# A change to a kernel

A Trainium2 kernel in raw Bass. Each change is traced through the code before it is run; then its result is given, and at the end why.

## The inputs

From the reference program:

~~~python
D_MODEL = 1024
BATCH = 1
SEQ = 256
DEPTH = 2
DEC_BATCH = 8
DEC_SEQ = 1
PAST_LEN = 2048
PAGE_SIZE = 128
D_MIX = D_MODEL
W_A = D_MIX // 2
RG_BLOCKS = 8
RG_BW = W_A // RG_BLOCKS
CONV_W = 4
RG_C = 8.0
W_B = D_MIX - W_A
HG_HEADS = 4
HG_DK = W_B // HG_HEADS
HG_DV = W_B // HG_HEADS
HK = HG_HEADS * HG_DK
HG_CHUNK = 64
D_IN = 2 * W_A + 2 * HK + 2 * W_B
D_FF = ((8 * D_MODEL // 3 + 255) // 256) * 256
N_EXPERTS = 8
TOP_K = 2
N_DENSE = (DEPTH + 1) // 2
N_MOE = DEPTH // 2
EPS = 1e-6
kernel_name = "hymba_style_rglru_hgrn2_moe_adaln_decode"
F32 = jnp.float32
_drawn_inputs = setup_inputs
def setup_inputs(seed: int = 0) -> dict:
    key = jax.random.key(seed)
    ks = iter(jax.random.split(key, 40))
    def nrm(shape, scale=1.0):
        return jax.random.normal(next(ks), shape, F32) * scale
    u = jax.random.uniform(next(ks), (DEPTH, W_A), F32, minval=0.9, maxval=0.999)
    s = u ** (1.0 / RG_C)
    rg_lambda = jnp.log(s) - jnp.log1p(-s)
    return {
        "x_prompt": nrm((BATCH, SEQ, D_MODEL)),
        "x_sample": nrm((DEC_BATCH, DEC_SEQ, D_MODEL)),
        "c_prompt": nrm((BATCH, D_MODEL)),
        "c_sample": nrm((DEC_BATCH, D_MODEL)),
        "state_rglru_h": nrm((DEPTH, DEC_BATCH, W_A)),
        "state_rglru_conv": nrm((DEPTH, DEC_BATCH, CONV_W - 1, W_A)),
        "state_hgrn": nrm((DEPTH, DEC_BATCH, HG_HEADS, HG_DK, HG_DV), 0.5),
        "mod_w": nrm((DEPTH, D_MODEL, 6 * D_MODEL), 0.5 * D_MODEL ** -0.5),
        "mod_b": nrm((DEPTH, 6 * D_MODEL), 0.02),
        "norm1_g": 1.0 + nrm((DEPTH, D_MODEL), 0.02),
        "norm2_g": 1.0 + nrm((DEPTH, D_MODEL), 0.02),
        "w_in": nrm((DEPTH, D_MODEL, D_IN), D_MODEL ** -0.5),
        "conv_w": nrm((DEPTH, CONV_W, W_A), CONV_W ** -0.5),
        "conv_b": nrm((DEPTH, W_A), 0.02),
        "rg_wa": nrm((DEPTH, RG_BLOCKS, RG_BW, RG_BW), RG_BW ** -0.5),
        "rg_ba": nrm((DEPTH, W_A), 0.02),
        "rg_wx": nrm((DEPTH, RG_BLOCKS, RG_BW, RG_BW), RG_BW ** -0.5),
        "rg_bx": nrm((DEPTH, W_A), 0.02),
        "rg_lambda": rg_lambda,
        "rg_out_g": 1.0 + nrm((DEPTH, W_A), 0.02),
        "hg_lb_logits": nrm((DEPTH, HK), 0.1),
        "hg_norm_g": 1.0 + nrm((DEPTH, W_B), 0.02),
        "w_out": nrm((DEPTH, D_MIX, D_MODEL), D_MIX ** -0.5),
        "ffn_w1": nrm((N_DENSE, D_MODEL, D_FF), D_MODEL ** -0.5),
        "ffn_w3": nrm((N_DENSE, D_MODEL, D_FF), D_MODEL ** -0.5),
        "ffn_w2": nrm((N_DENSE, D_FF, D_MODEL), D_FF ** -0.5),
        "router_w": nrm((N_MOE, D_MODEL, N_EXPERTS), D_MODEL ** -0.5),
        "moe_w1": nrm((N_MOE, N_EXPERTS, D_MODEL, D_FF), D_MODEL ** -0.5),
        "moe_w3": nrm((N_MOE, N_EXPERTS, D_MODEL, D_FF), D_MODEL ** -0.5),
        "moe_w2": nrm((N_MOE, N_EXPERTS, D_FF, D_MODEL), D_FF ** -0.5),
        "final_g": 1.0 + nrm((D_MODEL,), 0.02),
    }
def setup_inputs(seed=0):
    import zlib
    import numpy as np
    out = dict(_drawn_inputs(seed))
    spreads = {}
    factors = {'norm1_g': 2.754,
     'norm2_g': 4.389,
     'rg_ba': 8.0,
     'rg_bx': 6.847,
     'rg_out_g': 23.43,
     'hg_norm_g': 8.0,
     'final_g': 7.749}
    for name, (base, spread) in spreads.items():
        noise = np.random.default_rng([zlib.crc32(name.encode()), seed]).standard_normal(out[name].shape)
        drawn = base * np.exp(spread * noise) if base else spread * noise
        out[name] = __import__('jax').numpy.asarray(drawn.astype(out[name].dtype))
    for name, factor in factors.items():
        out[name] = (out[name] * factor).astype(out[name].dtype)
    return out
~~~

## The kernel

This version passes the check below. Parts that the changes do not touch are left out, as marked.

~~~python
import concourse.bass as bass
from concourse import mybir
from contextlib import ExitStack
D = 1024
T = 256
NS = 8
N = T + NS
P = 128
KC = D // P
L = 2
WA = 512
AC = WA // P
H = 4
U = 3072 // P
F = 2816
FC = F // P
NE = 8
CW = 4
EPS = 1e-6
COND = 1 + NS
LOT = 128
MAXLOTS = NE + 2 * N // (LOT + 1)
G = F // 256
R = 9
SLAB = 2048
LEVELS = 8
def trunk(nc, a, o):
# ... lines 28 to 30 left out
    ALU = mybir.AluOpType
    ACT = mybir.ActivationFunctionType
    AX = mybir.AxisListType
    ctx = ExitStack()
    with ctx:
        def sb(name, shape, dt=fp32):
            return ctx.enter_context(nc.sbuf_tensor(name, shape, dt))
        def sem(name):
            return ctx.enter_context(nc.semaphore(name))
        ring = sb("ring", [P, R, SLAB])
        xT = sb("xT", [P, KC, N])
        hT = sb("hT", [P, KC, N])
        par = sb("par", [P, 5 * P])
        modT = sb("modT", [P, L, 6 * KC, COND])
        uT = sb("uT", [P, U * N])
        mixed = nc.sbuf_base
        yT = sb("yT", [P, KC, N])
        AT = sb("AT", [P, 2, H, P])
        ATx = sb("ATx", [P, H, P])
        vtok = sb("vtok", [P, 2, H, P])
        S = sb("S", [P, NS * H, P])
# ... lines 52 to 59 left out
        ident = sb("ident", [P, P])
        ones = sb("ones", [P, P])
        mean = {w: sb(f"mean{w}", [P, P]) for w in (D, WA, P)}
        before = sb("before", [P, P])
        rtr = sb("rtr", [P, KC, NE])
        rs = sb("rs", [P, N])
        modA = sb("modA", [P, KC, COND])
        cond = sb("cond", [P, KC, COND])
# ... lines 68 to 72 left out
        outc = sb("outc", [P, 80])
        outr = [sb(f"outr{l}", [80, P]) for l in range(L)]
# ... lines 75 to 80 left out
        def split_at(name, n, offset, words):
            return [[nc.alloc_sbuf_tensor_at(f"{name}_{part}{i}", [P, words], f32r,
                                             offset=offset + 4 * words * (2 * i + x))
                     for i in range(n)] for x, part in enumerate(("hi", "lo"))]
# ... lines 85 to 88 left out
        ps = [ctx.enter_context(nc.psum_tensor(f"ps{i}", [P, 512], fp32)) for i in range(8)]
        u = uT[:, :].rearrange("p (c n) -> p c n", n=N)
        XA, GA, QB, FB, IB, GB = (u[:, 4 * i:4 * i + 4, :] for i in range(6))
        prow = uT[:, 0:5 * P].rearrange("p (t c) -> p t c", c=P)
        xrow = uT[:, 1024:1024 + 3 * D].rearrange("p (t c) -> p t c", c=D)
        modrow = uT[0:COND, 0:24 * P]
        yrow = xrow
        act = uT[:, 0:FC * N].rearrange("p (c n) -> p c n", n=N)
        h2tok = uT[:, 0:3 * D].rearrange("p (t c) -> p t c", c=D)
# ... lines 98 to 100 left out
        def lot(i):
            return ar[:, i * W4:(i + 1) * W4].rearrange("p (h n) -> p h n", n=N)
        xc, rg, ig, ag, mu, gt, g2 = (lot(i) for i in range(7))
        LD = [ar[:, 1024 * i:1024 * (i + 1)] for i in range(2)]
        LW = [ar[:, 2048 + 1024 * i:3072 + 1024 * i] for i in range(2)]
        keT = ar[:, 4096:5120].rearrange("p (t h d) -> p t h d", t=2, h=H)
# ... lines 107 to 117 left out
        sfin = ar[:, 5120:5632]
        MODB, G1, G2 = 0, 96, 112
        CWW, CB, BA, BX, LAM, OG, LBL, HG, FG, CP = 128, 160, 168, 176, 184, 192, 200, 208, 216, 224
        CS, SH, SCV = 256, 320, 384
        class Stream:
            def __init__(self):
                self.pos = self.n = 0
                self.loads = [0] * R
                self.user = [None] * R
            def take(self):
                s = self.pos % R
                before_, self.user[s] = self.user[s], self.n
                self.pos += 1
                self.n += 1
                self.loads[s] += 1
                return s, self.loads[s], before_
            def align(self):
                self.pos += -self.pos % R
        IT = 4 * R
        LS = 3 * G
        full = [sem(f"slot_full{i}") for i in range(R)]
        used = sem("slab_used")
        s_row = sem("param_rows_loaded")
        s_xrow = sem("x_rows_loaded")
# ... lines 142 to 152 left out
        s_mev = sem("mod_rows")
        s_mtr = sem("mod_transposed")
        s_mod = sem("mod_ready")
        s_sq = sem("squares_ready")
        s_ms = sem("mean_square_ready")
        s_rs = sem("rsqrt_ready")
# ... lines 159 to 167 left out
        s_tg = sem("gate_tanh")
# ... lines 169 to 190 left out
        s_sfs = sem("final_state_ready")
# ... lines 192 to 205 left out
        s_ocp = sem("vector_outputs_transposed")
        s_or = sem("vector_output_rows")
# ... lines 208 to 249 left out
            def __init__(self, eng, s, base=0):
                self.eng, self.s, self.n, self.base = eng, s, 0, base
            def __call__(self, ins):
                self.n += 1
                ins.then_inc(self.s, 1)
                self.eng.wait_ge(self.s, self.base + self.n)
        def wide(x, n):
            return x.unsqueeze(len(x.shape)).broadcast_to(list(x.shape) + [n])
        def slots(eng, i):
            def at(t):
                s = t % R
                per = len(range(s, LS, R))
                eng.wait_ge(full[s], i * (16 * per) + 16 * (LOADS[s] + t // R + 1))
                return ring[:, s, :]
            return at
        block = ctx.enter_context(nc.Block())
        @block.sync
        def _(sp):
            st = Stream()
            def load(src, base_used=None):
                s, _, prev = st.take()
                if prev is not None:
                    sp.wait_ge(used, prev + 1)
                w = src.shape[1] * src.shape[2]
                dst = ring[:, s, 0:w].rearrange("p (k n) -> p k n", k=src.shape[1])
                sp.dma_start(dst, src).then_inc(full[s], 16)
            for l in range(L):
                for g in range(24):
                    load(a["mod_w"][l].rearrange("(k p) n -> p k n", p=P)[:, :, g * 256:(g + 1) * 256])
            for l in range(L):
                for g in ORDER_SLABS:
                    load(a["w_in"][l].rearrange("(k p) n -> p k n", p=P)[:, :, g * 256:(g + 1) * 256])
                for g in range(4):
                    load(a["w_out"][l].rearrange("(k p) n -> p k n", p=P)[:, :, g * 256:(g + 1) * 256])
                if l == 0:
                    for g in range(G):
# ... lines 286 to 358 left out
        def _(pe):
            st = Stream()
            mm = nc.tensor.matmul
            def slab():
                s, n, _ = st.take()
                pe.wait_ge(full[s], 16 * n)
                return ring[:, s, :]
# ... lines 366 to 378 left out
                nc.tensor.transpose(b[:, T:N], xrow[0:NS, 2, c * P:(c + 1) * P], ident[0:NS, 0:NS])\
                    .then_inc(s_xTp, 1)
            pe.wait_ge(s_cond, 1)
            for l in range(L):
                for half in range(2):
                    for g in range(12):
                        n = 24 * l + 12 * half + g
                        w = slab()[:, 0:2048].rearrange("p (k n) -> p k n", k=KC)
                        if n >= 2:
                            pe.wait_ge(s_mev, n - 1)
                        for k in range(KC):
                            last = mm(ps[6 + g % 2][0:COND, 0:256], cond[:, k, :], w[:, k, :],
                                      start=(k == 0), stop=(k == KC - 1))
                        last.then_inc(used, 1)
                    pe.wait_ge(s_mev, 24 * l + 12 * half + 12)
                    if l or half:
                        pe.wait_ge(s_mod, 2 * l + half)
                    for c in range(24):
                        last = nc.tensor.transpose(ps[1][:, c * COND:(c + 1) * COND],
                                                   modrow[:, c * P:(c + 1) * P], ident[0:COND, 0:COND])
                    last.then_inc(s_mtr, 1)
            def mean_square(n, l):
                pe.wait_ge(s_sq, n)
                for k in range(KC):
                    last = mm(ps[0][:, 0:N], mean[D][:], yT[:, k, :], start=(k == 0), stop=(k == KC - 1))
                last.then_inc(s_ms, 1)
            def layer(l):
# ... lines 406 to 408 left out
                for grp in ORDER:
# ... lines 410 to 421 left out
                    if grp == 4:
# ... lines 423 to 430 left out
                        pe.wait_ge(s_gw, 64 * (l + 1))
                        for c in range(AC):
                            for w in range(2):
                                b = 4 + (2 * c + w) % 4
                                if c >= 2:
                                    pe.wait_ge(s_tg, 8 * l + 2 * c + w - 3)
                                mm(ps[b][:, 0:N], gw[:, w, c, :], xc[:, c, :], start=True, stop=True)\
                                    .then_inc(s_gp, 1)
                pe.wait_ge(s_u, U * (l + 1))
                pe.wait_ge(s_zs, l + 1)
                for c in range(AC):
                    last = mm(ps[7][:, 0:N], mean[WA][:], g2[:, c, :], start=(c == 0), stop=(c == AC - 1))
                last.then_inc(s_ms, 1)
                for v in range(LEVELS + 1):
                    pe.wait_ge(s_lw, (LEVELS + 1) * l + v + 1)
                    if v >= 2:
                        pe.wait_ge(s_lc, (LEVELS + 1) * l + v - 1)
                    lw = LW[v % 2].rearrange("p (h t) -> p h t", h=H)
                    if v == LEVELS:
# ... lines 450 to 457 left out
                                last = mm(ps[2 * (v % 2) + t][:, h * P:(h + 1) * P], kk, qq,
                                          start=True, stop=True)
                    last.then_inc(s_lp, 1)
                pe.wait_ge(s_ke, l + 1)
                for t in range(2):
                    for h in range(H):
                        last = nc.tensor.transpose(ps[4 + t][:, h * P:(h + 1) * P], ke[:, h, t * P:(t + 1) * P],
                                                   ident[:])
                last.then_inc(s_kp, 1)
                pe.wait_ge(s_lc, (LEVELS + 1) * (l + 1))
                for h in range(H):
                    b = ps[h // 2]
# ... lines 470 to 472 left out
                    last = mm(b[:, w + P:w + T], vtok[:, 1, h, :], AT[:, 1, h, :], start=False, stop=True)
                last.then_inc(s_op, 1)
                pe.wait_ge(s_keT, l + 1)
                for h in range(H):
                    for t in range(2):
                        last = mm(ps[6][:, h * P:(h + 1) * P], keT[:, t, h, :], vtok[:, t, h, :],
                                  start=(t == 0), stop=(t == 1))
                last.then_inc(s_sf, 1)
                for b in range(NS):
# ... lines 482 to 485 left out
                                  IB[:, h, T + b:T + b + 1].broadcast_to([P, P]), ident[:],
                                  start=True, stop=True)
                    last.then_inc(s_vb, 1)
                pe.wait_ge(s_vbd, NS * (l + 1))
                pe.wait_ge(s_keT, l + 1)
                for b in range(NS):
                    for h in range(H):
                        c = h * NS + b
                        last = mm(ps[4][:, c:c + 1], S[:, b * H + h, :], QB[:, h, T + b:T + b + 1],
                                  start=True, stop=True)
                last.then_inc(s_osp, 1)
                pe.wait_ge(s_os, l + 1)
                for h in range(H):
                    last = mm(ps[h][:, 0:N], mean[P][:], yT[:, AC + h, :], start=True, stop=True)
                last.then_inc(s_oms, 1)
                pe.wait_ge(s_y, l + 1)
                for g in range(4):
                    w = slab()[:, 0:2048].rearrange("p (k n) -> p k n", k=KC)
                    for m in range(2):
# ... lines 505 to 510 left out
                        if m == 0:
                            last.then_inc(s_wp, 1)
                    last.then_inc(used, 1)
                pe.wait_ge(s_oc, l + 1)
                nc.tensor.transpose(ps[6][0:80, 0:P], outc[:, :], ident[:]).then_inc(s_ocp, 1)
                mean_square(2 * l + 2, l)
                pe.wait_ge(s_h, 2 * l + 2)
            def dense():
                for g in range(G):
                    w1 = slab()[:, 0:2048].rearrange("p (k n) -> p k n", k=KC)
                    w3 = slab()[:, 0:2048].rearrange("p (k n) -> p k n", k=KC)
                    for m in range(2):
                        c = 2 * g + m
                        if c >= 3:
                            pe.wait_ge(s_fa, c - 2)
                        for x, w in enumerate((w1, w3)):
                            for k in range(KC):
                                last = mm(ps[c % 3 * 2 + x][:, 0:N], w[:, k, m * P:(m + 1) * P], hT[:, k, :],
                                          start=(k == 0), stop=(k == KC - 1))
                            if m == 0 and x == 1:
                                last.then_inc(s_fp, 1)
                            elif m == 1:
                                last.then_inc(used, 1)
                pe.wait_ge(s_fa, FC)
                for q in range(4):
                    if q >= 2:
                        pe.wait_ge(s_fx, 2 * q - 2)
                    for i, (k0, k1) in enumerate(DOWN):
                        w = slab()[:, 0:(k1 - k0) * 256].rearrange("p (k n) -> p k n", k=k1 - k0)
                        for m in range(2):
                            for k in range(k0, k1):
                                last = mm(ps[q % 2 * 2 + m][:, 0:N], w[:, k - k0, m * P:(m + 1) * P],
                                          act[:, k, :], start=(k == 0), stop=(k == FC - 1))
                            if i == 2 and m == 0:
                                last.then_inc(s_fd, 1)
                        last.then_inc(used, 1)
# ... lines 547 to 574 left out
            def gather(n, q):
                pe.wait_ge(s_sel, n + 1)
                for c in range(4 * q, 4 * q + 4):
                    for t in range(3):
                        last = mm(ps[7][:, c % 4 * P:c % 4 * P + P],
                                  h2tok[0:ROWS[t], t, c * P:(c + 1) * P], sel[0:ROWS[t], t, :],
                                  start=(t == 0), stop=(t == 2))
                last.then_inc(s_gth, 1)
            def turn_gates():
                for t in range(3):
                    last = nc.tensor.transpose(ps[7][:, t * P:t * P + ROWS[t]], gat[0:ROWS[t], t, :],
                                               ident[0:ROWS[t], 0:ROWS[t]])
                last.then_inc(s_gTp, 1)
            def products(out, x, xl, w, wl, start, stop):
                mm(out, x, w, start=start, stop=False)
                mm(out, x, wl, start=False, stop=False)
                return mm(out, xl, w, start=False, stop=stop)
# ... lines 592 to 675 left out
        def _(act_):
            A = nc.scalar.activation
            ch = Chain(act_, c_act)
            def rows(name, tile, r0, src, n):
                act_.dma_start(prow[r0:r0 + n, tile, :], src).then_inc(s_row, 16)
            def flat(x, names):
                return x.rearrange(names, p=P)
# ... lines 683 to 705 left out
            def gate_weights(l):
                for x, name in enumerate(("rg_wa", "rg_wx")):
                    for half in range(2):
                        src = a[name][l].rearrange("(c two) i j -> two i c j", two=2)[half]
                        act_.dma_start(gw[64 * half:64 * half + 64, x, :, 64 * half:64 * half + 64], src)\
                            .then_inc(s_gw, 16)
# ... lines 712 to 720 left out
            for c in range(KC):
                act_.wait_ge(s_xTp, c + 1)
                A(xT[:, c, :], ps[2 + c % 4][:, 0:N], ACT.Copy).then_inc(s_xT, 1)
            act_.wait_ge(s_dve0, 1)
            A(sm[:, 1, 0:8], sm[:, 0, 0:8], ACT.Exp, scale=-1.0)
            A(sm[:, 3, 0:8], sm[:, 2, 0:8], ACT.Exp).then_inc(s_act0, 1)
            for l in range(L):
                for half in range(2):
                    if l or half:
                        act_.wait_ge(s_mtr, 2 * l + half)
                    for g in range(12):
                        act_.wait_ge(used, 24 * l + 12 * half + g + 1)
                        A(modrow[:, g * 256:(g + 1) * 256], ps[6 + g % 2][0:COND, 0:256], ACT.Copy)\
                            .then_inc(s_mev, 1)
            def rsqrt(out, in_):
                ch(A(out, in_, ACT.Ln, bias=eps[:, 0:1]))
                return A(out, out, ACT.Exp, scale=-0.5)
            def norm(n):
                if n == 0:
                    act_.wait_ge(s_xT, KC)
                else:
                    act_.wait_ge(s_x, n)
                A(yT[:, :, :], xT[:, :, :], ACT.Square).then_inc(s_sq, 1)
            def layer(l):
# ... lines 745 to 751 left out
                for grp in ORDER:
                    for m in range(4):
                        if m % 2 == 0:
                            act_.wait_ge(s_up, (U // 2) * l + j // 2 + 1)
                        else:
                            act_.wait_ge(used, 48 + (12 + 4 + 34) * l + j // 2 + 1)
                        dst = xaP[:, m, CW - 1:] if grp == 0 else u[:, 4 * grp + m, :]
                        if grp == 0:
                            ch(A(u[:, m, T:N], ps[j % 4][:, T:N], ACT.Copy))
                            A(dst, ps[j % 4][:, 0:T], ACT.Copy).then_inc(s_u, 1)
                        else:
                            A(dst, ps[j % 4][:, 0:N], ACT.Copy).then_inc(s_u, 1)
# ... lines 764 to 773 left out
                    if grp == 4:
# ... lines 775 to 778 left out
                        for c in range(AC):
                            for w in range(2):
                                act_.wait_ge(s_gp, 8 * l + 2 * c + w + 1)
                                bias = sm[:, 4 + w, AC * l + c:AC * l + c + 1]
                                A((rg, ig)[w][:, c, :], ps[4 + (2 * c + w) % 4][:, 0:N], ACT.Tanh, bias=bias,
                                  scale=0.5).then_inc(s_tg, 1)
                        act_.wait_ge(s_rdy, l + 1)
                        for c in range(AC):
# ... lines 787 to 790 left out
                act_.wait_ge(s_gi, l + 1)
                A(gt, gt, ACT.Tanh, scale=0.7978845608028654).then_inc(s_tge, 1)
                act_.wait_ge(s_u, U * (l + 1))
                A(oT[:, :, :], GB, ACT.Tanh, scale=0.5).then_inc(s_tgb, 1)
                act_.wait_ge(s_m2, l + 1)
                A(mu, mu, ACT.Sqrt).then_inc(s_mu, 1)
                act_.wait_ge(s_ms, 3 * l + 2)
                rsqrt(rs[:, :], ps[7][:, 0:N]).then_inc(s_rs, 1)
                for v in range(1, LEVELS + 1):
                    act_.wait_ge(s_ld, LEVELS * l + v)
                    A(LD[v % 2], LD[v % 2], ACT.Exp).then_inc(s_le, 1)
                for h in range(H):
                    ins = A(ke[:, h, :], bT[:, h, :], ACT.Exp, scale=-1.0, bias=bT[:, h, T - 1:T])
                ins.then_inc(s_kx, 1)
                act_.wait_ge(s_kp, l + 1)
                ch(A(keT[:, 0], ps[4][:, :].rearrange("p (h e) -> p h e", h=H), ACT.Copy))
                A(keT[:, 1], ps[5][:, :].rearrange("p (h e) -> p h e", h=H), ACT.Copy).then_inc(s_keT, 1)
                act_.wait_ge(s_op, l + 1)
                ch(A(oT[:, 0:2, 0:T], ps[0][:, :].rearrange("p (h t) -> p h t", h=2), ACT.Copy))
                A(oT[:, 2:4, 0:T], ps[1][:, :].rearrange("p (h t) -> p h t", h=2), ACT.Copy)
                act_.wait_ge(s_sf, l + 1)
                act_.wait_ge(s_ke, l + 1)
                act_.wait_ge(s_kp, l + 1)
                A(sfin, ps[6][:, :], ACT.Copy).then_inc(s_sfs, 1)
                act_.wait_ge(s_sfs, l + 1)
                act_.dma_start(o["new_S_prompt"][l, 0].rearrange("h d e -> d h e"),
                               sfin.rearrange("p (h e) -> p h e", h=H)).then_inc(s_out, 16)
                outs[0] += 1
                act_.wait_ge(s_osp, l + 1)
                ch(A(oT[:, :, T:N], ps[4][:, 0:H * NS].rearrange("p (h b) -> p h b", h=H), ACT.Copy))
                A(yT[:, AC:, :], oT[:, :, :], ACT.Square).then_inc(s_os, 1)
                act_.wait_ge(s_vbd, NS * (l + 1))
                act_.dma_start(o["new_S_sample"][l].rearrange("b h d e -> d (b h) e"), S[:, :, :])\
                    .then_inc(s_out, 16)
                outs[0] += 1
                act_.wait_ge(s_oms, l + 1)
                for h in range(H):
                    ch(A(LN_OUT(h), ps[h][:, 0:N], ACT.Ln, bias=eps[:, 0:1]))
                A(ar[:, 0:W4], ar[:, 0:W4], ACT.Exp, scale=-0.5).then_inc(s_ors, 1)
                if l + 1 < L:
                    act_.wait_ge(s_out, 16 * outs[0])
                    act_.wait_ge(s_osp, l + 1)
                    act_.dma_start(S[:, :, :], a["state_hgrn"][l + 1].rearrange("b h d e -> d (b h) e"))\
                        .then_inc(s_S, 16)
                    gate_weights(l + 1)
                act_.wait_ge(s_ocp, l + 1)
                A(outr[l][:, :], ps[6][0:80, 0:P], ACT.Copy).then_inc(s_or, 1)
                act_.wait_ge(s_or, l + 1)
                for dst, r0, n_ in (
                        (o["new_h_prompt"][l, 0].rearrange("(c p) -> c p", p=P), 0, 4),
# ... lines 841 to 851 left out
            def LN_OUT(h):
                return ar[:, h * N:(h + 1) * N]
            layer(0)
            for c in range(FC):
                if c % 2 == 0:
                    act_.wait_ge(s_fp, c // 2 + 1)
                else:
                    act_.wait_ge(used, 48 + 16 + c + 1)
                if c >= 2:
                    act_.wait_ge(s_fa, c - 1)
                A(fsg[c % 2], ps[c % 3 * 2][:, 0:N], ACT.Silu).then_inc(s_fs, 1)
# ... lines 863 to 873 left out
            def gathered(n, q):
                act_.wait_ge(s_gth, n * 2 + q + 1)
                cp(hgH[:, 4 * q:4 * q + 4, :], ps[7][:, :].rearrange("p (c j) -> p c j", c=4)).then_inc(s_hgH, 1)
            def outputs(n):
                act_.wait_ge(used, n * LS + SLABS)
                for m in range(2):
                    cp(ytok[:, m * 512:(m + 1) * 512], ps[4 + m][:, :]).then_inc(s_yt, 1)
# ... lines 881 to 921 left out
        def _(dve):
            V = nc.vector
# ... lines 924 to 964 left out
            ch(V.memset(lb[:, 0, :], 0.0))
            ch(tt(lb[:, 1, :], e[:, 4:8], sm[:, 10, 0:4], ALU.mult))
            ch(ts(omlb[:], lb[:], -1.0, 1.0, ALU.mult, ALU.add))
            for l in range(L):
                for half in range(2):
                    dve.wait_ge(s_mtr, 2 * l + half + 1)
                    c0 = 24 * half
                    tt(modT[:, l, c0:c0 + 24, :], ps[1][:, 0:24 * COND].rearrange("p (c b) -> p c b", b=COND),
                       wide(par[:, MODB + 48 * l + c0:MODB + 48 * l + c0 + 24], COND), ALU.add)\
                        .then_inc(s_mod, 1)
            dve.wait_ge(s_mod, 2 * L)
            def modulate(l, which, gcol):
                sc = modT[:, l, (3 * which + 1) * KC:(3 * which + 2) * KC, :]
                shf = modT[:, l, 3 * which * KC:(3 * which + 1) * KC, :]
                ch(stt(modA[:, :, :], sc, 1.0, wide(par[:, gcol + KC * l:gcol + KC * (l + 1)], COND),
                       ALU.add, ALU.mult))
                dve.wait_ge(s_rs, 3 * l + (1 if which == 0 else 3))
                ch(tt(hT[:, :, :], xT[:, :, :], rs[:, :].unsqueeze(1).broadcast_to([P, KC, N]), ALU.mult))
                for c in range(KC):
                    ts(hT[:, c, 0:T], hT[:, c, 0:T], modA[:, c, 0:1], shf[:, c, 0:1], ALU.mult, ALU.add)
                ch(tt(hT[:, :, T:N], hT[:, :, T:N], modA[:, :, 1:COND], ALU.mult))
                tt(hT[:, :, T:N], hT[:, :, T:N], shf[:, :, 1:COND], ALU.add).then_inc(s_h, 1)
            def residual(l, part, c, bank):
                gate = modT[:, l, (3 * part + 2) * KC + c, :]
                stt(xT[:, c, 0:T], bank[:, 0:T], gate[:, 0:1], xT[:, c, 0:T], ALU.mult, ALU.add)
                ch(tt(sm[:, 11, 0:NS], bank[:, T:N], gate[:, 1:COND], ALU.mult))
                return tt(xT[:, c, T:N], xT[:, c, T:N], sm[:, 11, 0:NS], ALU.add)
            def layer(l):
# ... lines 993 to 1077 left out
                def diff(v):
                    h2 = 1 << (v - 1)
                    b4 = bT[:, :, :].rearrange("p h (n two i) -> p (h n) two i", two=2, i=h2)
                    d4 = LD[v % 2].rearrange("p (n two i) -> p n two i", two=2, i=h2)
                    mid = b4[:, :, 0, h2 - 1:h2]
                    n = b4.shape[1]
                    midb = mid.broadcast_to([P, n, h2])
                    ch(tt(d4[:, :, 1, :], b4[:, :, 1, :], midb, ALU.subtract))
                    tt(d4[:, :, 0, :], midb, b4[:, :, 0, :], ALU.subtract).then_inc(s_ld, 1)
                def take(v):
                    dve.wait_ge(s_lp, (LEVELS + 1) * l + v + 1)
                    if l or v:
                        dve.wait_ge(s_lc, (LEVELS + 1) * l + v)
                    if v == LEVELS:
                        V.tensor_copy(ATx[:, :, :], ps[0][:, :].rearrange("p (h t) -> p h t", h=H))\
                            .then_inc(s_lc, 1)
                        return
                    for t in range(2):
                        ins = V.copy_predicated(AT[:, t], mask[:, v, :].unsqueeze(1).broadcast_to([P, H, P]),
                                                ps[2 * (v % 2) + t][:, :].rearrange("p (h t) -> p h t", h=H))
                    ins.then_inc(s_lc, 1)
# ... lines 1099 to 1113 left out
                    ins.then_inc(s_lw, 1)
                    take(v - 1)
                take(LEVELS)
                dve.wait_ge(s_kx, l + 1)
                tt(ke, ke, FB[:, :, 0:T], ALU.mult).then_inc(s_ke, 1)
                dve.wait_ge(s_S1, l + 1)
                for b in range(NS):
# ... lines 1121 to 1127 left out
                dve.wait_ge(s_ors, l + 1)
                ch(tt(yT[:, AC:, :], oT[:, :, :], ar[:, 0:W4].rearrange("p (h n) -> p h n", n=N), ALU.mult))
                tt(yT[:, AC:, :], yT[:, AC:, :], GB, ALU.mult).then_inc(s_y, 1)
                for c in range(KC):
                    if c % 2 == 0:
                        dve.wait_ge(s_wp, 4 * l + c // 2 + 1)
                    else:
                        dve.wait_ge(used, 48 + 50 * l + 12 + c // 2 + 1)
                    if c:
                        dve.wait_ge(s_x1, KC * l + c)
                    ins = residual(l, 0, c, ps[c % 4])
# ... lines 1139 to 1146 left out
            for c in range(KC):
                if c % 2 == 0:
                    dve.wait_ge(s_fd, c // 2 + 1)
                else:
                    dve.wait_ge(used, 48 + 16 + 22 + 3 * (c // 2 + 1))
                if c:
                    dve.wait_ge(s_fx, c)
                residual(0, 1, c, ps[c // 2 % 2 * 2 + c % 2]).then_inc(s_fx, 1)
# ... lines 1155 to 1211 left out
            def gathered(n, q):
                dve.wait_ge(s_hgH, n * 2 + q + 1)
                tt(hgL[:, 4 * q:4 * q + 4, :], ps[7][:, :].rearrange("p (c j) -> p c j", c=4),
                   hgH[:, 4 * q:4 * q + 4, :].bitcast(fp32), ALU.subtract).then_inc(s_hgL, 1)
            TILES = [(slice(0, ROWS[t]), t) for t in range(3)]
# ... lines 1217 to 1280 left out
ORDER = (3, 2, 0, 4, 1, 5)
ORDER_SLABS = tuple(2 * g + h for g in ORDER for h in range(2))
DOWN = ((0, 8), (8, 16), (16, 22))
PARAM_LOADS = 4 + 7 + 4 + 2
LN64 = 6 * 0.6931471805599453
def _loads():
    n = [0] * R
    for pos in range(48 + 16 + 34 + 16):
        n[pos % R] += 1
    return n
LOADS = _loads()
ROWS = (P, P, NS)
LOT_ORDER = tuple(x for g in range(G) for x in ([(0, g), (1, g)] + ([(2, g - 1)] if g else []))) + ((2, G - 1),)
SLABS = 48 + 16 + 34 + 16
FORM_AT = {LOT_ORDER.index((0, g + 1)) if g < G - 1 else 3 * G - 1: g for g in range(G)}
TURN_AT = {LOT_ORDER.index((0, g + 1)) if g < G - 1 else 3 * G - 2: g for g in range(G)}
SCATTER_AT = {4 + 2 * c: c for c in range(KC)}
ADD_AT = {t + 3: c for t, c in SCATTER_AT.items()}
CHOOSE_AT = {25 + k: k for k in range(3)}
GATES_AT = 22
DOWN_AT = {LOT_ORDER.index((2, g)): g for g in range(G)}
_INS = ["x_prompt", "x_sample", "c_prompt", "c_sample", "state_rglru_h", "state_rglru_conv", "state_hgrn",
# ... lines 1303 to 1305 left out
_OUTS = [("y_prompt", (1, T, D)), ("y_sample", (NS, 1, D)), ("new_h_prompt", (L, 1, WA)),
# ... lines 1307 to 1309 left out
def kernel(**inputs):
# ... lines 1311 to 1315 left out
    for name in _INS:
        x = np.ascontiguousarray(inputs[name])
        arrays[f"in_{name}"] = x
        ins[name] = nc.dram_tensor(f"in_{name}", x.shape, mybir.dt.from_np(x.dtype), kind="ExternalInput").ap()
    for name, shape in _OUTS:
        outs[name] = nc.dram_tensor(f"out_{name}", shape, mybir.dt.float32, kind="ExternalOutput").ap()
# ... lines 1322 to 1325 left out
~~~

## The check

Each version is built for the chip and then run in the instruction-level simulator with its race detector on. The run must end, and the outputs must be finite and agree with the reference within bounds. A version can fail by a data race, a semaphore race, a deadlock, NaN or inf, wrong values, a read of memory that it has not written, or a refusal by the build. The simulator fills memory that was never written with NaN and refuses most reads of bytes that still belong to an earlier tile. The race detector takes semaphore waits and drains, with what follows from them, as order. Queue order serves between TensorE's matmuls and transposes, except in the row-tile case below; on another engine it does not order a compute instruction's write after an earlier compute instruction's read, whatever the distance. It also counts as data races, when nothing orders them, two engines on one PSUM bank and 32-partition quadrant, reads included; two matmuls from different row tiles of one tiling mode into one bank and quadrant; and two Pool instructions in which different Q7 cores both read or both write the same 16 partitions, the cores being counted from each operand's start partition. A wait on an engine's compute instruction covers its earlier compute instructions. Most reads of SBUF or PSUM bytes last written under another tensor's name are refused, padding included.

## Change 1, to the kernel above

~~~diff
--- before.py
+++ after.py
@@ -91,7 +91,7 @@
         XA, GA, QB, FB, IB, GB = (u[:, 4 * i:4 * i + 4, :] for i in range(6))
         prow = uT[:, 0:5 * P].rearrange("p (t c) -> p t c", c=P)
         xrow = uT[:, 1024:1024 + 3 * D].rearrange("p (t c) -> p t c", c=D)
-        modrow = uT[0:COND, 0:24 * P]
+        modrow = hT[0:COND, :, :].rearrange("p c n -> p (c n)")[:, 0:512].rearrange("p (i n) -> p i n", i=2)
         yrow = xrow
         act = uT[:, 0:FC * N].rearrange("p (c n) -> p c n", n=N)
         h2tok = uT[:, 0:3 * D].rearrange("p (t c) -> p t c", c=D)
@@ -135,6 +135,11 @@
                 self.pos += -self.pos % R
         IT = 4 * R
         LS = 3 * G
+        def mod_rows(n):
+            return ps[6 + n % 2 if n < MOD_DONE[0] else 7][0:COND, 0:256]
+        def mod_columns(n, count=1):
+            o_ = 256 + 2 * COND * (n - max(x for x in MOD_BATCH if x <= n))
+            return ps[7][:, o_:o_ + 2 * COND * count].rearrange("p (c b) -> p c b", b=COND)
         full = [sem(f"slot_full{i}") for i in range(R)]
         used = sem("slab_used")
         s_row = sem("param_rows_loaded")
@@ -273,12 +278,15 @@
                 w = src.shape[1] * src.shape[2]
                 dst = ring[:, s, 0:w].rearrange("p (k n) -> p k n", k=src.shape[1])
                 sp.dma_start(dst, src).then_inc(full[s], 16)
-            for l in range(L):
-                for g in range(24):
+            def projections(n0, n1):
+                for n in range(n0, n1):
+                    l, g = divmod(n, MG)
                     load(a["mod_w"][l].rearrange("(k p) n -> p k n", p=P)[:, :, g * 256:(g + 1) * 256])
+            projections(0, MOD_DONE[0])
             for l in range(L):
                 for g in ORDER_SLABS:
                     load(a["w_in"][l].rearrange("(k p) n -> p k n", p=P)[:, :, g * 256:(g + 1) * 256])
+                projections(MOD_DONE[l], MOD_DONE[l + 1])
                 for g in range(4):
                     load(a["w_out"][l].rearrange("(k p) n -> p k n", p=P)[:, :, g * 256:(g + 1) * 256])
                 if l == 0:
@@ -379,24 +387,32 @@
                 nc.tensor.transpose(b[:, T:N], xrow[0:NS, 2, c * P:(c + 1) * P], ident[0:NS, 0:NS])\
                     .then_inc(s_xTp, 1)
             pe.wait_ge(s_cond, 1)
-            for l in range(L):
-                for half in range(2):
-                    for g in range(12):
-                        n = 24 * l + 12 * half + g
-                        w = slab()[:, 0:2048].rearrange("p (k n) -> p k n", k=KC)
-                        if n >= 2:
-                            pe.wait_ge(s_mev, n - 1)
-                        for k in range(KC):
-                            last = mm(ps[6 + g % 2][0:COND, 0:256], cond[:, k, :], w[:, k, :],
-                                      start=(k == 0), stop=(k == KC - 1))
-                        last.then_inc(used, 1)
-                    pe.wait_ge(s_mev, 24 * l + 12 * half + 12)
-                    if l or half:
-                        pe.wait_ge(s_mod, 2 * l + half)
-                    for c in range(24):
-                        last = nc.tensor.transpose(ps[1][:, c * COND:(c + 1) * COND],
-                                                   modrow[:, c * P:(c + 1) * P], ident[0:COND, 0:COND])
-                    last.then_inc(s_mtr, 1)
+            mods = [0, 0]
+            def turn_rows():
+                n = mods[1]
+                pe.wait_ge(s_mev, n + 1)
+                if n and n in MOD_BATCH:
+                    pe.wait_ge(s_mod, MOD_BATCH.index(n))
+                for c in range(2):
+                    last = nc.tensor.transpose(mod_columns(n)[:, c, :], modrow[:, n % 2, c * P:(c + 1) * P],
+                                               ident[0:COND, 0:COND])
+                last.then_inc(s_mtr, 1)
+                mods[1] += 1
+            def project(count):
+                for _ in range(count):
+                    n = mods[0]
+                    w = slab()[:, 0:2048].rearrange("p (k n) -> p k n", k=KC)
+                    ahead = 2 if n < MOD_DONE[0] else 1
+                    if n >= ahead:
+                        pe.wait_ge(s_mev, n + 1 - ahead)
+                    for k in range(KC):
+                        last = mm(mod_rows(n), cond[:, k, :], w[:, k, :], start=(k == 0), stop=(k == KC - 1))
+                    last.then_inc(used, 1)
+                    mods[0] += 1
+                    if mods[1] < n:
+                        turn_rows()
+            project(MOD_DONE[0])
+            turn_rows()
             def mean_square(n, l):
                 pe.wait_ge(s_sq, n)
                 for k in range(KC):
@@ -431,15 +447,16 @@
                         pe.wait_ge(s_gw, 64 * (l + 1))
                         for c in range(AC):
                             for w in range(2):
-                                b = 4 + (2 * c + w) % 4
-                                if c >= 2:
-                                    pe.wait_ge(s_tg, 8 * l + 2 * c + w - 3)
+                                b = 4 + (2 * c + w) % 3
+                                if 2 * c + w >= 3:
+                                    pe.wait_ge(s_tg, 8 * l + 2 * c + w - 2)
                                 mm(ps[b][:, 0:N], gw[:, w, c, :], xc[:, c, :], start=True, stop=True)\
                                     .then_inc(s_gp, 1)
                 pe.wait_ge(s_u, U * (l + 1))
+                project(FILL[l][0])
                 pe.wait_ge(s_zs, l + 1)
                 for c in range(AC):
-                    last = mm(ps[7][:, 0:N], mean[WA][:], g2[:, c, :], start=(c == 0), stop=(c == AC - 1))
+                    last = mm(ps[6][:, 0:N], mean[WA][:], g2[:, c, :], start=(c == 0), stop=(c == AC - 1))
                 last.then_inc(s_ms, 1)
                 for v in range(LEVELS + 1):
                     pe.wait_ge(s_lw, (LEVELS + 1) * l + v + 1)
@@ -458,6 +475,7 @@
                                 last = mm(ps[2 * (v % 2) + t][:, h * P:(h + 1) * P], kk, qq,
                                           start=True, stop=True)
                     last.then_inc(s_lp, 1)
+                    project(FILL[l][1][v])
                 pe.wait_ge(s_ke, l + 1)
                 for t in range(2):
                     for h in range(H):
@@ -473,6 +491,7 @@
                     last = mm(b[:, w + P:w + T], vtok[:, 1, h, :], AT[:, 1, h, :], start=False, stop=True)
                 last.then_inc(s_op, 1)
                 pe.wait_ge(s_keT, l + 1)
+                pe.wait_ge(s_rs, 3 * l + 2)
                 for h in range(H):
                     for t in range(2):
                         last = mm(ps[6][:, h * P:(h + 1) * P], keT[:, t, h, :], vtok[:, t, h, :],
@@ -486,6 +505,7 @@
                                   IB[:, h, T + b:T + b + 1].broadcast_to([P, P]), ident[:],
                                   start=True, stop=True)
                     last.then_inc(s_vb, 1)
+                    project(FILL[l][2][b])
                 pe.wait_ge(s_vbd, NS * (l + 1))
                 pe.wait_ge(s_keT, l + 1)
                 for b in range(NS):
@@ -494,10 +514,14 @@
                         last = mm(ps[4][:, c:c + 1], S[:, b * H + h, :], QB[:, h, T + b:T + b + 1],
                                   start=True, stop=True)
                 last.then_inc(s_osp, 1)
+                project(FILL[l][3])
                 pe.wait_ge(s_os, l + 1)
                 for h in range(H):
                     last = mm(ps[h][:, 0:N], mean[P][:], yT[:, AC + h, :], start=True, stop=True)
                 last.then_inc(s_oms, 1)
+                project(FILL[l][4])
+                turn_rows()
+                assert mods[1] == MOD_DONE[l + 1]
                 pe.wait_ge(s_y, l + 1)
                 for g in range(4):
                     w = slab()[:, 0:2048].rearrange("p (k n) -> p k n", k=KC)
@@ -724,14 +748,13 @@
             act_.wait_ge(s_dve0, 1)
             A(sm[:, 1, 0:8], sm[:, 0, 0:8], ACT.Exp, scale=-1.0)
             A(sm[:, 3, 0:8], sm[:, 2, 0:8], ACT.Exp).then_inc(s_act0, 1)
-            for l in range(L):
-                for half in range(2):
-                    if l or half:
-                        act_.wait_ge(s_mtr, 2 * l + half)
-                    for g in range(12):
-                        act_.wait_ge(used, 24 * l + 12 * half + g + 1)
-                        A(modrow[:, g * 256:(g + 1) * 256], ps[6 + g % 2][0:COND, 0:256], ACT.Copy)\
-                            .then_inc(s_mev, 1)
+            rowed = [0]
+            def mod_row(count):
+                for n in range(rowed[0], rowed[0] + count):
+                    act_.wait_ge(used, MOD_SLAB[n] + 1)
+                    A(modrow[:, n % 2, :], mod_rows(n), ACT.Copy).then_inc(s_mev, 1)
+                rowed[0] += count
+            mod_row(MOD_DONE[0])
             def rsqrt(out, in_):
                 ch(A(out, in_, ACT.Ln, bias=eps[:, 0:1]))
                 return A(out, out, ACT.Exp, scale=-0.5)
@@ -754,7 +777,7 @@
                         if m % 2 == 0:
                             act_.wait_ge(s_up, (U // 2) * l + j // 2 + 1)
                         else:
-                            act_.wait_ge(used, 48 + (12 + 4 + 34) * l + j // 2 + 1)
+                            act_.wait_ge(used, W_IN[l] + j // 2 + 1)
                         dst = xaP[:, m, CW - 1:] if grp == 0 else u[:, 4 * grp + m, :]
                         if grp == 0:
                             ch(A(u[:, m, T:N], ps[j % 4][:, T:N], ACT.Copy))
@@ -780,7 +803,7 @@
                             for w in range(2):
                                 act_.wait_ge(s_gp, 8 * l + 2 * c + w + 1)
                                 bias = sm[:, 4 + w, AC * l + c:AC * l + c + 1]
-                                A((rg, ig)[w][:, c, :], ps[4 + (2 * c + w) % 4][:, 0:N], ACT.Tanh, bias=bias,
+                                A((rg, ig)[w][:, c, :], ps[4 + (2 * c + w) % 3][:, 0:N], ACT.Tanh, bias=bias,
                                   scale=0.5).then_inc(s_tg, 1)
                         act_.wait_ge(s_rdy, l + 1)
                         for c in range(AC):
@@ -792,16 +815,22 @@
                 A(gt, gt, ACT.Tanh, scale=0.7978845608028654).then_inc(s_tge, 1)
                 act_.wait_ge(s_u, U * (l + 1))
                 A(oT[:, :, :], GB, ACT.Tanh, scale=0.5).then_inc(s_tgb, 1)
+                fill = FILL[l]
+                mod_row(1)
                 act_.wait_ge(s_m2, l + 1)
                 A(mu, mu, ACT.Sqrt).then_inc(s_mu, 1)
+                mod_row(fill[0] - 1)
                 act_.wait_ge(s_ms, 3 * l + 2)
-                rsqrt(rs[:, :], ps[7][:, 0:N]).then_inc(s_rs, 1)
+                rsqrt(rs[:, :], ps[6][:, 0:N]).then_inc(s_rs, 1)
                 for v in range(1, LEVELS + 1):
                     act_.wait_ge(s_ld, LEVELS * l + v)
                     A(LD[v % 2], LD[v % 2], ACT.Exp).then_inc(s_le, 1)
+                    if v >= 2:
+                        mod_row(fill[1][v - 2])
                 for h in range(H):
                     ins = A(ke[:, h, :], bT[:, h, :], ACT.Exp, scale=-1.0, bias=bT[:, h, T - 1:T])
                 ins.then_inc(s_kx, 1)
+                mod_row(sum(fill[1][LEVELS - 1:]))
                 act_.wait_ge(s_kp, l + 1)
                 ch(A(keT[:, 0], ps[4][:, :].rearrange("p (h e) -> p h e", h=H), ACT.Copy))
                 A(keT[:, 1], ps[5][:, :].rearrange("p (h e) -> p h e", h=H), ACT.Copy).then_inc(s_keT, 1)
@@ -816,9 +845,11 @@
                 act_.dma_start(o["new_S_prompt"][l, 0].rearrange("h d e -> d h e"),
                                sfin.rearrange("p (h e) -> p h e", h=H)).then_inc(s_out, 16)
                 outs[0] += 1
+                mod_row(sum(fill[2]))
                 act_.wait_ge(s_osp, l + 1)
                 ch(A(oT[:, :, T:N], ps[4][:, 0:H * NS].rearrange("p (h b) -> p h b", h=H), ACT.Copy))
                 A(yT[:, AC:, :], oT[:, :, :], ACT.Square).then_inc(s_os, 1)
+                mod_row(fill[3])
                 act_.wait_ge(s_vbd, NS * (l + 1))
                 act_.dma_start(o["new_S_sample"][l].rearrange("b h d e -> d (b h) e"), S[:, :, :])\
                     .then_inc(s_out, 16)
@@ -827,6 +858,8 @@
                 for h in range(H):
                     ch(A(LN_OUT(h), ps[h][:, 0:N], ACT.Ln, bias=eps[:, 0:1]))
                 A(ar[:, 0:W4], ar[:, 0:W4], ACT.Exp, scale=-0.5).then_inc(s_ors, 1)
+                mod_row(fill[4])
+                assert rowed[0] == MOD_DONE[l + 1]
                 if l + 1 < L:
                     act_.wait_ge(s_out, 16 * outs[0])
                     act_.wait_ge(s_osp, l + 1)
@@ -856,7 +889,7 @@
                 if c % 2 == 0:
                     act_.wait_ge(s_fp, c // 2 + 1)
                 else:
-                    act_.wait_ge(used, 48 + 16 + c + 1)
+                    act_.wait_ge(used, FFN + c + 1)
                 if c >= 2:
                     act_.wait_ge(s_fa, c - 1)
                 A(fsg[c % 2], ps[c % 3 * 2][:, 0:N], ACT.Silu).then_inc(s_fs, 1)
@@ -965,14 +998,14 @@
             ch(V.memset(lb[:, 0, :], 0.0))
             ch(tt(lb[:, 1, :], e[:, 4:8], sm[:, 10, 0:4], ALU.mult))
             ch(ts(omlb[:], lb[:], -1.0, 1.0, ALU.mult, ALU.add))
-            for l in range(L):
-                for half in range(2):
-                    dve.wait_ge(s_mtr, 2 * l + half + 1)
-                    c0 = 24 * half
-                    tt(modT[:, l, c0:c0 + 24, :], ps[1][:, 0:24 * COND].rearrange("p (c b) -> p c b", b=COND),
-                       wide(par[:, MODB + 48 * l + c0:MODB + 48 * l + c0 + 24], COND), ALU.add)\
-                        .then_inc(s_mod, 1)
-            dve.wait_ge(s_mod, 2 * L)
+            def mod_batch(i):
+                n0, n1 = MOD_BATCH[i:i + 2]
+                dve.wait_ge(s_mtr, n1)
+                tt(modT[:, :, :, :].rearrange("p l c b -> p (l c) b")[:, 2 * n0:2 * n1, :],
+                   mod_columns(n0, n1 - n0), wide(par[:, MODB + 2 * n0:MODB + 2 * n1], COND), ALU.add)\
+                    .then_inc(s_mod, 1)
+            mod_batch(0)
+            dve.wait_ge(s_mod, 1)
             def modulate(l, which, gcol):
                 sc = modT[:, l, (3 * which + 1) * KC:(3 * which + 2) * KC, :]
                 shf = modT[:, l, 3 * which * KC:(3 * which + 1) * KC, :]
@@ -1114,6 +1147,7 @@
                     ins.then_inc(s_lw, 1)
                     take(v - 1)
                 take(LEVELS)
+                mod_batch(2 * l + 1)
                 dve.wait_ge(s_kx, l + 1)
                 tt(ke, ke, FB[:, :, 0:T], ALU.mult).then_inc(s_ke, 1)
                 dve.wait_ge(s_S1, l + 1)
@@ -1128,11 +1162,13 @@
                 dve.wait_ge(s_ors, l + 1)
                 ch(tt(yT[:, AC:, :], oT[:, :, :], ar[:, 0:W4].rearrange("p (h n) -> p h n", n=N), ALU.mult))
                 tt(yT[:, AC:, :], yT[:, AC:, :], GB, ALU.mult).then_inc(s_y, 1)
+                mod_batch(2 * l + 2)
+                dve.wait_ge(s_mod, 2 * l + 3)
                 for c in range(KC):
                     if c % 2 == 0:
                         dve.wait_ge(s_wp, 4 * l + c // 2 + 1)
                     else:
-                        dve.wait_ge(used, 48 + 50 * l + 12 + c // 2 + 1)
+                        dve.wait_ge(used, W_OUT[l] + c // 2 + 1)
                     if c:
                         dve.wait_ge(s_x1, KC * l + c)
                     ins = residual(l, 0, c, ps[c % 4])
@@ -1148,7 +1184,7 @@
                 if c % 2 == 0:
                     dve.wait_ge(s_fd, c // 2 + 1)
                 else:
-                    dve.wait_ge(used, 48 + 16 + 22 + 3 * (c // 2 + 1))
+                    dve.wait_ge(used, FFN + 2 * G + 3 * (c // 2 + 1))
                 if c:
                     dve.wait_ge(s_fx, c)
                 residual(0, 1, c, ps[c // 2 % 2 * 2 + c % 2]).then_inc(s_fx, 1)
@@ -1283,15 +1319,26 @@
 DOWN = ((0, 8), (8, 16), (16, 22))
 PARAM_LOADS = 4 + 7 + 4 + 2
 LN64 = 6 * 0.6931471805599453
+MG = 24
+MOD_DONE = (8, 32, 48)
+MOD_BATCH = (0, 8, 8 + 13, 32, 32 + 13, 48)
+FILL = ((4, (1,) * 9, (1,) * 8, 2, 1), (4, (1,) * 9, (0, 0, 0, 0, 0, 0, 0, 1), 1, 1))
+assert all(a + sum(b) + sum(c) + d + e == MOD_DONE[l + 1] - MOD_DONE[l]
+           for l, (a, b, c, d, e) in enumerate(FILL))
+W_IN = (MOD_DONE[0], MOD_DONE[1] + 16 + 34)
+W_OUT = tuple(W_IN[l] + 12 + MOD_DONE[l + 1] - MOD_DONE[l] for l in range(2))
+FFN = W_OUT[0] + 4
+assert FFN + 34 == W_IN[1]
+MOD_SLAB = tuple(range(8)) + tuple(W_IN[l] + 12 + i for l in range(2) for i in range(MOD_DONE[l + 1] - MOD_DONE[l]))
+SLABS = W_OUT[1] + 4
 def _loads():
     n = [0] * R
-    for pos in range(48 + 16 + 34 + 16):
+    for pos in range(SLABS):
         n[pos % R] += 1
     return n
 LOADS = _loads()
 ROWS = (P, P, NS)
 LOT_ORDER = tuple(x for g in range(G) for x in ([(0, g), (1, g)] + ([(2, g - 1)] if g else []))) + ((2, G - 1),)
-SLABS = 48 + 16 + 34 + 16
 FORM_AT = {LOT_ORDER.index((0, g + 1)) if g < G - 1 else 3 * G - 1: g for g in range(G)}
 TURN_AT = {LOT_ORDER.index((0, g + 1)) if g < G - 1 else 3 * G - 2: g for g in range(G)}
 SCATTER_AT = {4 + 2 * c: c for c in range(KC)}
~~~

### Trace

1. Hunks in order.
- `modrow` moves from uT to partitions 0..8 of hT, 512 columns viewed as two slots of 256.
- `mod_rows(n)`: ps[6 + n % 2] for n < 8, else ps[7], columns 0:256. `mod_columns(n)`: ps[7] from column 256, 18 columns per n.
- sync: loads in the order 8 mod_w, 12 w_in, 24 mod_w, 4 w_out, and so on.
- PE: `turn_rows` (waits s_mev, s_mod; increments s_mtr) and `project` (waits slab, s_mev; increments used).
- PE layer: gate banks 4..6; mean square in ps[6]; `project(FILL...)` at five places; an added wait on s_rs.
- ACT: `mod_row`, gate and rsqrt banks, new used thresholds.
- DVE: `mod_batch(i)` at three places, a wait on s_mod, new used thresholds.
- Constants: MOD_DONE, MOD_BATCH, FILL, W_IN, W_OUT, FFN, MOD_SLAB, SLABS.

2. Constants. FILL[0] sums to 4+9+8+2+1 = 24 = 32-8. FILL[1] sums to 4+9+1+1+1 = 16 = 48-32. W_IN[0]=8, W_OUT[0]=8+12+24=44, FFN=48, W_IN[1]=32+50=82=48+34, W_OUT[1]=82+12+16=110, SLABS=114, which equals the old 48+16+34+16. Both asserts hold, and the load order on sync matches the order of `slab()` calls in PE.

3. Shapes. A batch of 13 reaches column 256+18*13 = 490, within 512. modT flattened has 96 columns and 2*48 = 96; par has MODB 0..95, up to G1 = 96. Transposing [9,128] to [128,9] uses a 9x9 identity. These are legal operands.

4. Are the modulation columns ready in time? `modulate(0, 0, ...)` uses columns 0..15, so n 0..7, batch 0. Residual 0 needs columns 16..23 and layer 1 needs 48..63, so n up to 31, batches 1 and 2; `dve.wait_ge(s_mod, 2 * l + 3)` asks for 3. Layer 1 asks for 5 of 5 batches. The values are available wherever they are used.

5. modrow slots. ACT writes slot n % 2 after `used` reaches MOD_SLAB[n]+1, which is matmul n. PE issued turn n-2 before matmul n, and the Trainium skill's TensorE page says matmuls complete in program order. So the wait covers the transposes of row n-2 and the slot reuse is ordered. In layer 0, `act_.wait_ge(s_u, U * (l + 1))` and the used wait stand after the w_in matmuls that read hT; before the next modulate, DVE has waited on s_mtr for all rows. The hT alias closes in the printed lines.

6. Bank 7 in the first phase. Question: can ACT read `mod_rows(n)` in ps[7] while PE writes `mod_columns` in ps[7]? By hand:
- n=0: matmul to ps[6], used=1; `if mods[1] < n` is 0<0, no turn. ACT copies row 0 from ps[6], s_mev=1.
- n=1: `ahead` is 2, no wait. Matmul to ps[7][0:9, 0:256], used=2. Then mods[1]=0<1 calls `turn_rows()` for row 0, with `pe.wait_ge(s_mev, n + 1)` = 1. Its transposes write ps[7][:, 256:274].
- ACT after row 0 waits `used` >= 2 and reads ps[7][0:9, 0:256].
The PE transpose has waited only for s_mev 1, which is row 0. ACT's read of row 1 has waited only for matmul 1, which precedes the transpose. Neither waits for the other. The columns differ, but both touch bank 7 in quadrant 0. The Trainium skill's PSUM page says a different address in the same bank and quadrant still collides, and the check counts this as a data race.

7. Does some later line close it? The next s_mev wait in PE, at n=3, is 2 and comes after the transposes of row 0. The s_mod wait is only taken for `n and n in MOD_BATCH`. Nothing stands between matmul 1 and turn 0 except s_mev 1. The pair is unordered.

8. Middle trip, n=12 in layer 0. `ahead` is 1: PE waits s_mev 12 (row 11 copied), runs matmul 12 into ps[7], increments used, then turns row 11 into ps[7] at 256+18*3 = 310. ACT's copy of row 12 waits only for that used increment. Same conflict with even n too, since all rows are in ps[7] from n=8.

9. Waits around DVE's batch 1: `mod_batch(2 * l + 1)` for l=0 waits s_mtr 21. How many turns has PE made by then? The first phase ends with 8 turns. Project 8 makes none (8<8 false), 9 turns row 8, and so on. FILL[0][0]=4 gives n 8..11 and the nine levels give n 12..20; project 20 turns row 19, so s_mtr=20. PE then runs `pe.wait_ge(s_ke, l + 1)`. The printed increment of s_ke, `tt(ke, ke, FB...)`, stands in DVE after `mod_batch`. Row 20 is turned by project 21, in the s_vb loop, past the s_ke wait. So DVE waits for s_mtr 21 and PE waits for s_ke 1: a cycle, met well into layer 0.

10. Other banks. Gates: k=2c+w, bank 4+k%3, from k=3 a wait on s_tg 8l+k-2, which is tanh k-3 done. rsqrt reads ps[6], and PE's later write of ps[6] has `pe.wait_ge(s_rs, 3 * l + 2)`. Both hold. The banks used by the s_vb broadcast matmuls stand in left-out lines and stay undecided.

11. Level loop, ACT against PE. Project 12+p waits for row 11+p, copied after exp p+1, which needs s_ld p+1; PE has by then posted p+1 of s_lp. No cycle is visible in that stretch apart from step 9.

12. Weighing. The bank 7 conflict between ACT's copy of row 1 and PE's transposes of row 0 exists on every schedule and comes at the second of 48 projections, before layer 0. The cycle of step 9 is also certain but comes much later, so it would show only if the conflict were not reported first. The forecast is a data race on ps[7], with deadlock as the alternative.

Verdict before the run: it fails with a data race (chance of passing: 2 in 100).

### Result

The version failed with a data race.

~~~text
PsumBankConflict: PSUM bank conflict (core 0): Activation READ(ps7) and the earlier PE WRITE(ps7) both use PSUM bank 7, partitions 0-31, and nothing orders them: the earlier instruction is PE instruction #47 and engine Activation is only synchronized with PE instructions through #45.
Prior Instruction I-934 :  PE Matmult out=[dt.float32@ps7_set+265:[[512, 128], [1, 9]]] in=[dt.float32@ident_set:[[128, 9], [1, 9]], dt.float32@hT_set+128:[[2112, 9], [1, 128]]] start_tensor_calc=True stop_tensor_calc=True is_transpose=True tile_size=(32, 128) tile_position=(0, 0)  update:S[mod_transposed]++1
Current Instruction I-4386 : ACT Activation wait:S[slab_used]>=2 out=[dt.float32@hT_set+256:[[2112, 9], [1, 256]]] in=[dt.float32@ps7_set:[[512, 9], [1, 256]], 0, 1, 0] func=ActivationFunctionType.Copy  update:S[mod_rows]++1
~~~

## Trying a fix

Step 6: PE #47 is row 0's last transpose, at `ps7_set+265`; ACT's row 1 copy waits only `slab_used` 2, covering #45. `turn_rows()` must precede matmul n. Step 9's cycle needs row 20 turned before `s_ke`, which then also guards batch reads.

~~~diff
--- before.py
+++ after.py
@@ -403,4 +403,6 @@
                     n = mods[0]
                     w = slab()[:, 0:2048].rearrange("p (k n) -> p k n", k=KC)
+                    if mods[1] < n:
+                        turn_rows()
                     ahead = 2 if n < MOD_DONE[0] else 1
                     if n >= ahead:
@@ -410,6 +412,4 @@
                     last.then_inc(used, 1)
                     mods[0] += 1
-                    if mods[1] < n:
-                        turn_rows()
             project(MOD_DONE[0])
             turn_rows()
@@ -477,4 +477,5 @@
                     last.then_inc(s_lp, 1)
                     project(FILL[l][1][v])
+                turn_rows()
                 pe.wait_ge(s_ke, l + 1)
                 for t in range(2):
~~~

The `used` increment that ACT awaits for row n now follows the transposes of row n-1, which wait for that row's copy. After the level loop `s_mtr` reaches 21 and 45, so `mod_batch` ends before `s_ke`, and PE's next ps[7] matmul follows it. The turn's `s_mev` wait needs only ACT work posted after `s_kx`. The remaining risk is a left-out user of ps[7] or a left-out slab count; passing is likely. Chance of passing: 80 in 100.

The patched version passed the check.

The run confirms that the patched version passes in the simulator; it was not run on a chip. The patch cures the conflict, since `used` for row n now follows the transposes of row n-1. It gives up, before layer 0, matmul n overlapping the copy of row n-1, even where n uses `ps[6]`. The try's "must precede matmul n" is stricter than needed for even n there, since row n is then copied from `ps[6]`. Sending only those early transposes to `ps[1]` would have left the conflict of step 8, and inside the layers `ps[1]` takes level products. No run tested the hunk after the level loop alone.

## Why change 1 failed

The deciding rule stands in the check and on the Trainium skill's PSUM page: two engines on one bank and quadrant need an order, even at different columns.

The original kernel wrote its transposes to `ps[1]`, after `s_mev` covered all 12 rows of the half.

A chip can be harmed: that page measured `PSUM_COLLISION` and mostly wrong reads when a TensorE write meets a ScalarE read. That needs the accesses to overlap in time.

The trace in hindsight. Step 6 decided it: it names the reported pair, bank and waits.

Step 7 is false in "The next s_mev wait in PE, at n=3, is 2". The next is `project` at n=2, waiting for 1; the value 2 is first awaited by the turn of row 1, also in that pass. Its conclusion stands.

Step 11 is false in "copied after exp p+1" at both ends. Row 11 is copied before `rsqrt`, and row 19 after the `ke` exponentials; the formula holds for p = 1 to 7.

Step 9 recounts correctly, but its deadlock was never reported by a run. The patched version lacks that cycle, because row 20 is turned after the level loop.

Step 10 left the broadcast banks open, on left-out lines. The patched version keeps those lines, and its run reported no conflict on them.

To carry over. When a pipelined stage is moved into spare columns of a PSUM bank, pair each access there with every access by another engine to that bank and quadrant, reads included, and find the waits that order them. When a batch size is chosen, count the producer's increments issued before its next wait on that consumer.
